# A change to a kernel

A Trainium2 kernel in raw Bass. Each change is traced through the code before it is run; then its result is given, and at the end why.

## The inputs

From the reference program:

~~~python
D_MODEL = 1024
BATCH = 1
SEQ = 1024
DEPTH = 2
DEC_BATCH = 8
DEC_SEQ = 8
PAST_LEN = 8192
PAGE_SIZE = 128
N_HEADS = 4
DQK = D_MODEL // (2 * N_HEADS)
DV = D_MODEL // N_HEADS
QK_WIDTH = N_HEADS * DQK
V_WIDTH = N_HEADS * DV
GATE_RANK = 16
GATE_TAU = 16.0
D_FF = -(-8 * D_MODEL // (3 * 256)) * 256
CHUNK = 64
EPS = 1e-6
FORGET_BIAS = 3.0
N_MLSTM = (DEPTH + 1) // 2
N_GLA = DEPTH // 2
MLSTM_IN = 2 * QK_WIDTH + 2 * V_WIDTH + 2 * N_HEADS
GLA_IN = 2 * QK_WIDTH + 2 * V_WIDTH + GATE_RANK
SPLIT_MAIN = [QK_WIDTH, 2 * QK_WIDTH, 2 * QK_WIDTH + V_WIDTH, 2 * QK_WIDTH + 2 * V_WIDTH]
kernel_name = "hybrid_mlstm_gla_decoder_step"
_drawn_inputs = setup_inputs
def setup_inputs(seed: int = 0) -> dict:
    key = jax.random.key(seed)
    ks = jax.random.split(key, 24)
    f32 = jnp.float32
    nrm = lambda k, shape, s: jax.random.normal(k, shape, f32) * s
    gain = lambda k, shape: 1.0 + nrm(k, shape, 0.05)
    return {
        "x_prompt": nrm(ks[0], (BATCH, SEQ, D_MODEL), 1.0),
        "x_sample": nrm(ks[1], (DEC_BATCH, DEC_SEQ, D_MODEL), 1.0),
        "state_mlstm_C": nrm(ks[2], (N_MLSTM, DEC_BATCH, N_HEADS, DQK, DV), 0.1),
        "state_mlstm_n": nrm(ks[3], (N_MLSTM, DEC_BATCH, N_HEADS, DQK), 0.5),
        "state_mlstm_m": nrm(ks[4], (N_MLSTM, DEC_BATCH, N_HEADS), 1.0),
        "state_gla_S": nrm(ks[5], (N_GLA, DEC_BATCH, N_HEADS, DQK, DV), 0.1),
        "g_pre_mix": gain(ks[6], (DEPTH, D_MODEL)),
        "g_post_mix": gain(ks[7], (DEPTH, D_MODEL)),
        "g_pre_ffn": gain(ks[8], (DEPTH, D_MODEL)),
        "g_post_ffn": gain(ks[9], (DEPTH, D_MODEL)),
        "w_in_mlstm": nrm(ks[10], (N_MLSTM, D_MODEL, MLSTM_IN), D_MODEL ** -0.5),
        "b_i_mlstm": nrm(ks[11], (N_MLSTM, N_HEADS), 0.1),
        "b_f_mlstm": FORGET_BIAS + nrm(ks[12], (N_MLSTM, N_HEADS), 0.5),
        "g_head_mlstm": gain(ks[13], (N_MLSTM, V_WIDTH)),
        "w_out_mlstm": nrm(ks[14], (N_MLSTM, V_WIDTH, D_MODEL), V_WIDTH ** -0.5),
        "w_in_gla": nrm(ks[15], (N_GLA, D_MODEL, GLA_IN), D_MODEL ** -0.5),
        "w_gate2_gla": nrm(ks[16], (N_GLA, GATE_RANK, QK_WIDTH), GATE_RANK ** -0.5),
        "b_gate_gla": nrm(ks[17], (N_GLA, QK_WIDTH), 0.1),
        "g_head_gla": gain(ks[18], (N_GLA, V_WIDTH)),
        "w_out_gla": nrm(ks[19], (N_GLA, V_WIDTH, D_MODEL), V_WIDTH ** -0.5),
        "w_ffn_gate": nrm(ks[20], (DEPTH, D_MODEL, D_FF), D_MODEL ** -0.5),
        "w_ffn_up": nrm(ks[21], (DEPTH, D_MODEL, D_FF), D_MODEL ** -0.5),
        "w_ffn_down": nrm(ks[22], (DEPTH, D_FF, D_MODEL), D_FF ** -0.5),
    }
def setup_inputs(seed=0):
    import zlib
    import numpy as np
    out = dict(_drawn_inputs(seed))
    spreads = {}
    factors = {}
    for name, (base, spread) in spreads.items():
        noise = np.random.default_rng([zlib.crc32(name.encode()), seed]).standard_normal(out[name].shape)
        drawn = base * np.exp(spread * noise) if base else spread * noise
        out[name] = __import__('jax').numpy.asarray(drawn.astype(out[name].dtype))
    for name, factor in factors.items():
        out[name] = (out[name] * factor).astype(out[name].dtype)
    return out
~~~

## The kernel

This version passes the check below. Parts that the changes do not touch are left out, as marked.

~~~python
from contextlib import ExitStack
import numpy as np
import concourse.bass as bass
from concourse import mybir
F32 = mybir.dt.float32
F32R = mybir.dt.float32r
U32 = mybir.dt.uint32
ALU = mybir.AluOpType
ACT = mybir.ActivationFunctionType
P = 128
D = 1024
KD = D // P
SEQ = 1024
NB, DS = 8, 8
TS = NB * DS
T = SEQ + TS
L = 128
NC = SEQ // L
H = 4
# ... lines 20 to 24 left out
QK_SCALE = float(P) ** -0.5
# ... lines 26 to 30 left out
NT = (512, 576)
# ... lines 32 to 40 left out
NPROJ = 25
NW = 3
class Unit:
    def __init__(self, kind, layer, blk, i, j=0):
# ... lines 45 to 50 stand in the diff
class Norm:
    def __init__(self, n, sub, blk, mixed):
        self.n, self.sub, self.blk, self.mixed = n, sub, blk, mixed
        self.post = None if sub < 0 else (V_POST_MIX if sub % 2 == 0 else V_POST_FFN) + KD * (sub // 2)
        self.pre = None if sub == 3 else (V_PRE_MIX if sub % 2 else V_PRE_FFN) + KD * ((sub + 1) // 2)
class Plan:
    def __init__(self):
        self.units = []
        self.at = {}
        self.norms = [Norm(n, *f) for n, f in enumerate((
            (-1, 0, 0), (-1, 1, 0), (0, 0, 4), (0, 1, 9), (1, 0, 9), (2, 0, 13), (1, 1, 13), (2, 1, 18), (3, 0, 18), (3, 1, 18)))]
# ... lines 62 to 83 left out
        self.at[u.kind, u.layer, u.blk, u.i, u.j] = len(self.units)
# ... lines 85 to 91 left out
    def ffn(self, layer, blk):
        U = lambda kind, i, j=0: Unit(kind, layer, blk, i, j)
# ... lines 94 to 96 left out
        return out + [U("D", PAIRS - 1, 0), U("D", PAIRS - 1, 1)]
    def banks(self):
        at, n = 0, 0
# ... lines 100 to 106 stand in the diff
                mine = range(at, at + NG[u.blk])
                vacated = {}
                for b in mine:
                    if held[b]:
                        vacated[held[b][0]] = max(vacated.get(held[b][0], 0), held[b][1])
                counts[by] += 1
                u.groups.append(Group(n, at, vacated, counts[by]))
                for b in mine:
                    held[b] = (by, counts[by])
                at = (at + NG[u.blk]) % 4
                n += 1
    def tag(self, unit, *tag):
        self.units[unit].tags.append(tag)
def schedule(plan):
    at, units = plan.at, plan.units
# ... lines 122 to 126 left out
    def norm(sub, blk, u, posts=(), pres=()):
# ... lines 128 to 133 left out
        if pres:
            u = beside(u + 1)
            tag(u, "rstd", n, 1)
        for k0, k1 in pres:
            u = beside(u + 1)
            tag(u, "pre", n, k0, k1)
        return u
    ones = [(k, k + 1) for k in range(KD)]
# ... lines 142 to 147 stand in the diff
        u += 1
    tag(u, "rstd", 1, 1)
    for k0, k1 in twos:
        u += 1
        tag(u, "pre", 1, k0, k1)
# ... lines 153 to 241 left out
def order(plan):
    count = {"sum": 0, "rstd": 0, "post": 0, "pre": 0}
    N = plan.norms
    seen = []
    def take(what, n):
        count[what] += 1
        if n not in seen:
# ... lines 249 to 255 stand in the diff
            N[n].sum0 = take("sum", n)
        if u.kind == "D" and u.i == PAIRS - 1 and u.j == 0:
            n = plan.norm[2 * u.layer + 1, u.blk].n
            N[n].sum0 = take("sum", n)
        for t in u.tags:
            if t[0] == "sumx" and t[2] == 0:
                N[t[1]].sum1 = take("sum", t[1])
            if t[0] == "rstd":
# ... lines 264 to 273 left out
def wait(eng, sem, value):
    if value > 0:
        eng.wait_ge(sem, value)
# ... lines 277 to 279 left out
def memory(nc, ctx):
    g = Program()
    g.ps = ctx.enter_context(nc.psum_tensor("ps", [P, 8, 512], F32))
    def sb(name, shape, dt=F32):
        return ctx.enter_context(nc.sbuf_tensor(name, shape, dt))
    g.region = sb("region", [P, REGION // 4])
    base = nc.sbuf_base - REGION
    g.HH = [sb(f"HH{b}", [P, KD, NT[b]], F32R) for b in range(2)]
    g.HL = [sb(f"HL{b}", [P, KD, NT[b]], F32R) for b in range(2)]
    g.Y = [sb(f"Y{b}", [P, KD, NT[b]]) for b in range(2)]
# ... lines 290 to 294 left out
    g.E = sb("evicted", [P, 3, NT[1]])
# ... lines 296 to 298 left out
    g.avg = sb("avg", [P, P])
    g.vec = sb("vec", [P, NVEC])
    g.eps = sb("eps", [P, 1])
    g.mask = sb("mask", [P, L])
    g.mask8 = sb("mask8", [TS, TS])
    g.bmr = sb("batch_rows", [TS, NB])
    g.lmask = sb("level_masks", [P, NLV + 1, L], U32)
    g.reset = sb("reset", [P, L + TS])
    g.negi = sb("negi", [H, H])
    g.bi = sb("bias_if", [H, 2])
    g.W2 = sb("w_gate2", [16, H * P])
    g.NAT = sb("per_token", [P, NC + 1, 3 * H])
    g.DEC = sb("decay", [P, NC + NB, H])
    g.MP = sb("m_before", [H, NC + NB])
    g.DL = sb("declog", [H, NC + NB])
    g.DD = sb("decdiag", [H, NC + NB, H])
    g.NS = sb("n_columns", [P, (NB + 1) * H])
# ... lines 316 to 318 left out
    at = {"n": 0, "m": 0, "l": 0}
# ... lines 320 to 327 left out
    n.xs = piece("n", "xs", [P, KD, NT[1]])
    n.R = piece("n", "rstd", [P, NT[1]])
    n.acc = piece("n", "sum", [P, NT[1]])
# ... lines 331 to 349 left out
    x.KD = piece("l", "k_decayed", [P, H, L])
# ... lines 351 to 360 left out
    g.PT = nc.dram_tensor("proj_scratch", [28, P, T], F32, kind="Internal").ap()
    g.UW = nc.dram_tensor("row_scratch", [2, H, T], F32, kind="Internal").ap()
    g.XD = nc.dram_tensor("x_scratch", [KD, P, T], F32, kind="Internal").ap()
    return g
# ... lines 365 to 371 stand in the diff
    "masked", "decays", "q_ready", "k_ready", "scores", "k_copied", "v_copied", "num", "kv", "small", "sq_ready",
    "ln_ready", "est", "yn", "state_added", "y_turned", "y_gated", "y_hi", "y_lo",
    "args", "level_exp", "level_ready", "level_done", "merged", "eb", "kd_arg", "kd_exp", "kd_ready", "cleared",
# ... lines 375 to 381 stand in the diff
    for name, n in RINGS:
        s[name] = [nc.alloc_semaphore(f"{name}{j}") for j in range(n)]
    every = [x for v in s.values() for x in (v if isinstance(v, list) else [v])]
    ps = g.ps
# ... lines 386 to 388 left out
    def bank(b, blk):
        return ps[:, b:b + NG[blk], 0:GW[blk]]
    def toks(blk):
        return slice(T0[blk], T0[blk] + NT[blk])
# ... lines 393 to 408 left out
    before = None
    for u in units:
        u.hid0 = n_hid
        if u.kind in "PG":
            u.after_p = u.kind == "G" and before == "P"
            before = u.kind
# ... lines 415 to 423 left out
    for u in units:
        if u.kind == "P" and u.i >= 17:
            gained += 1
            u.gained = gained
    def unit(kind, layer, blk, i, j=0):
        return units[plan.at[kind, layer, blk, i, j]]
    rstds_before = {}
    n = 1
    for i, u in enumerate(units):
        for t in u.tags:
            rstds_before[i, t] = n
            if t[0] == "rstd":
                n += 1
    def rstds_by(layer, blk):
        first = CHUNKS[blk][0]
        name = "ma" if layer == 0 else "la"
        return next(v for (i, t), v in rstds_before.items() if t == (name, first) and units[i].layer == layer)
    SUM = lambda i, k: 8 * i + k
    with nc.Block() as block:
        @block.sync
        def _(sp):
            def load(n):
                u = units[n]
                wait(sp, s["w_lo"], n - NW + 1)
                sp.dma_start(g.wst[:, n % NW, :], weight(u)).then_inc(s["w_landed"][n % NW], 16)
# ... lines 449 to 455 stand in the diff
                    sp.wait_ge(s["x_stored"], 16 * (6 + KD))
                wait(sp, s["y_lo"], N.mixed)
                src = a["xT"] if N.sub <= 0 else g.XD
                sp.dma_start(g.n.xs[:, :, 0:NT[b]], src[:, :, toks(b)].rearrange("k p t -> p k t")
                             ).then_inc(s["xs_landed"], 16)
            def post(n, k0, k1):
                N = norms[n]
                b = N.blk
                if N.pre is None:
                    for k in range(k0, k1):
                        sp.wait_ge(s["x_added"], SUM(N.post0, k + 1))
                        sp.dma_start(a["yT"][k, :, toks(b)], g.n.xs[:, k, 0:NT[b]]).then_inc(
                            s["x_stored" if N.blk == 0 else "y_stored"], 16)
                elif k1 == KD:
                    sp.wait_ge(s["x_added"], SUM(N.post0, KD))
                    sp.dma_start(g.XD[:, :, toks(b)].rearrange("k p t -> p k t"), g.n.xs[:, :, 0:NT[b]]
                                 ).then_inc(s["x_stored"], 16)
            def evicted(u):
                if u.kind != "P" or u.i == 0:
                    return
# ... lines 476 to 482 stand in the diff
                for j in range(3):
                    sp.wait_ge(s["stored"][j], 16 * unit("P", layer, blk, i).stores[j])
            def rows(blk, j):
                if j != 2:
                    return
                Y = g.Y[blk]
                sp.wait_ge(s["gate_dve"], 13 * blk + 8)
                sp.dma_start(g.UW[0, :, toks(blk)], Y[0:H, 5, :]).then_inc(s["rows_stored"], 16)
                sp.wait_ge(s["gate_act"], 5 * blk + 4)
                sp.dma_start(g.UW[1, :, toks(blk)], Y[0:H, 2, :]).then_inc(s["rows_stored"], 16)
                if blk:
                    sp.dma_start(a["m_prompt"], Y[0:H, 4, 511:512]).then_inc(s["m_stored"], 16)
# ... lines 495 to 517 left out
            def region_free(layer, blk):
                n = {(0, 0): 1, (0, 1): 2, (1, 0): 4, (1, 1): 6}[layer, blk]
                sp.wait_ge(s["norm_lo"], SUM(norms[n].pre0, 8))
# ... lines 521 to 537 left out
            def lgate(blk, h):
                sp.wait_ge(s["b_cum"], 4 * blk + h + 1)
                sp.dma_start(g.PT[24 + h, :, toks(blk)], g.Y[blk][:, 3 + h, :]).then_inc(s["b_stored"], 16)
# ... lines 541 to 566 left out
            def c_load(layer, st):
                half, b = divmod(st, NB)
                if 4 * layer + st // 4:
                    sp.wait_ge(s["c_stored"][st % 4], 16 * (4 * layer + st // 4))
                src = C_in[layer].rearrange("l b h d v -> (l b) d h v")[b, :, 2 * half:2 * half + 2, :]
                CS = (g.x if layer else g.m).CS
                sp.dma_start(CS[:, st % 4, :, 0:DV], src).then_inc(s["c_landed"][st % 4], 16)
            def state_out(layer):
                sp.wait_ge(s["state_added"], NC * (layer + 1))
                dst = a["S_prompt" if layer else "C_prompt"].rearrange("l b h d v -> (l b d) h v")
                sp.dma_start(dst, g.C[:, :, 0:DV]).then_inc(s["outs"], 16)
# ... lines 578 to 589 left out
            def ss(layer, st):
                half, b = divmod(st, NB)
                sp.wait_ge(s["b_added"], 16 * layer + st + 1)
                dst = C_out[layer].rearrange("l b h d v -> (l b) d h v")[b, :, 2 * half:2 * half + 2, :]
                CS = (g.x if layer else g.m).CS
                sp.dma_start(dst, CS[:, st % 4, :, 0:DV]).then_inc(s["c_stored"][st % 4], 16)
                if st >= 1 and st + 3 < 16:
                    c_load(layer, st + 3)
            def sh(layer, half):
                if layer == 0 and half:
                    sp.wait_ge(s["n_saved"], 17)
                    sp.dma_start(a["n_out"], g.NS[:, :]).then_inc(s["outs"], 16)
# ... lines 602 to 623 stand in the diff
                    load(n + 3)
                evicted(u)
                for t in u.tags:
                    if t[0] in steps:
                        steps[t[0]](*t[1:])
            sp.wait_ge(s["y_stored"], 16 * KD)
            sp.wait_ge(s["x_stored"], 16 * (6 + KD))
            sp.wait_ge(s["outs"], 48)
# ... lines 632 to 638 stand in the diff
                whi, wlo = g.whi[:, n % NW, :], g.wlo[:, n % NW, :]
                W = GW[blk]
                for q, k in enumerate(ks):
                    if ready is not None:
                        pe.wait_ge(s["norm_lo"], ready + q + 1)
                    for m, (w, x) in enumerate(((wlo, hi), (whi, hi), (whi, lo))):
                        for t in range(NG[blk]):
                            mm = pe.matmul(ps[:, grp.bank + t, 0:W], wsl(w, k), x[:, k, t * W:(t + 1) * W],
                                           start=(q == 0 and m == 0), stop=(q == len(ks) - 1 and m == 2))
                mm.then_inc(s["groups"], 1)
            def free(grp):
                for by, count in grp.vacated.items():
                    pe.wait_ge(s["left_act" if by == "act" else "left_dve"], count)
            def dense(n, u):
                b = u.blk
                pe.wait_ge(s["w_lo"], n + 1)
                if u.kind == "D":
                    if u.j == 0:
                        pe.wait_ge(s["hid_lo_ready"], unit("U", u.layer, b, 2 * u.i + 1).hid)
# ... lines 658 to 670 left out
            def rstd(n, which):
                N = norms[n]
                i, r = (N.sum1, N.rstd1) if which else (N.sum0, N.rstd0)
                b = N.blk
                pe.wait_ge(s["summed"], SUM(i, 8))
                wait(pe, s["rstd_steps"], 5 * r)
                wait(pe, s["y_gated"], N.mixed)
                for t in range(NG[b]):
                    mm = pe.matmul(ps[:, M0 + t, 0:GW[b]], g.avg[:, :], g.n.acc[:, t * GW[b]:(t + 1) * GW[b]],
                                   start=True, stop=True)
                mm.then_inc(s["means"], 1)
            def mgates(blk, j):
                if j != 3:
                    return
                Y = g.Y[blk]
# ... lines 686 to 695 left out
            def ma(c):
                n = SIZE(c)
                if c in (0, 4):
                    pe.wait_ge(s["rstd_steps"], 5 * rstds_by(0, BLOCK(c)))
# ... lines 700 to 747 left out
            def lgate(blk, h):
                b = blk
                Y = g.Y[b]
                if h == 0:
                    pe.wait_ge(s["left_act"], unit("P", 1, b, 0).groups[0].ev)
# ... lines 753 to 759 left out
            def la(c):
                n = SIZE(c)
                if c in (0, 4):
                    pe.wait_ge(s["rstd_steps"], 5 * rstds_by(1, BLOCK(c)))
# ... lines 764 to 813 left out
            def ss(layer, st):
# ... lines 815 to 832 left out
                pe.wait_ge(s["c_landed"][st % 4], 16 * (4 * layer + st // 4 + 1))
# ... lines 834 to 836 left out
                for i in range(2):
                    mm = pe.matmul(ps[0:TS, M0 + i, 0:W], x.QB[:, st % 2, i, :], x.CS[:, st % 4, i, :],
                                   start=False, stop=(b == NB - 1))
                mm.then_inc(s["b_inter"], 1)
                pe.wait_ge(s["kb"], i0 + 1)
                wait(pe, s["b_added"], i0)
                for i in range(2):
                    mm = pe.matmul(ps[:, M0 + 2 + i, 0:W], x.KB[:, st % 2, i, :], x.V[0:TS, 2 * half + i, :],
                                   start=True, stop=True)
# ... lines 846 to 854 stand in the diff
                        steps[t[0]](*t[1:])
        @block.scalar
        def _(act):
            table = {"now": None}
            def exps():
                if table["now"] != "exp":
                    act.preload_act_table_set("natural_log_exp_and_others")
                    table["now"] = "exp"
            def hi(n):
                act.wait_ge(s["w_landed"][n % NW], 16 * (n // NW + 1))
                if n >= NW:
                    act.wait_ge(s["groups"], units[n - NW].groups[-1].n + 1)
                act.activation(g.whi[:, n % NW, :], g.wst[:, n % NW, :], ACT.Copy).then_inc(s["w_hi"], 1)
            def square(i, k, src, b):
                j = SUM(i, k)
                wait(act, s["summed"], j - 1)
                dst = g.n.sq[:, j % 2, 0:NT[b]]
                act.activation(grouped(dst, b) if src.shape != dst.shape else dst, src, ACT.Square
                               ).then_inc(s["squared"], 1)
            def evict(u):
# ... lines 875 to 880 stand in the diff
                                       ).then_inc(s["left_act"], 1)
                        return
                    wait(act, s["stored"][u.slot], 16 * u.before[u.slot])
                    wait(act, s["hid_lo_ready"], u.hid0)
                    func, scale = ACT.Copy, 1.0
                    if (u.layer == 0 and 5 <= u.i < 9) or (u.layer == 1 and 1 <= u.i < 5):
                        scale = QK_SCALE
# ... lines 888 to 890 left out
                    act.activation(grouped(g.E[:, u.slot, 0:NT[b]], b), bank(grp.bank, b), func, scale=scale
                                   ).then_inc(s["left_act"], 1)
                elif u.kind == "W":
                    grp = u.groups[0]
                    N = plan.norm[2 * u.layer, b]
                    act.wait_ge(s["groups"], grp.n + 1)
# ... lines 897 to 905 left out
                    act.activation(grouped(g.Y[b][:, u.i, :], b), bank(grp.bank, b), ACT.Copy).then_inc(s["left_act"], 1)
                elif u.kind == "G":
                    grp = u.groups[0]
                    c = u.i % 2
                    act.wait_ge(s["groups"], grp.n + 1)
                    if u.after_p:
                        for j in range(3):
                            act.wait_ge(s["stored"][j], 16 * u.stores[j])
                    if u.i < 2:
                        wait(act, s["hid_lo_ready"], u.hid0 - u.i)
                    else:
                        act.wait_ge(s["left_dve"], unit("U", u.layer, b, u.i - 2).groups[0].ev)
                    act.activation(grouped(g.E[:, c, 0:NT[b]], b), bank(grp.bank, b), ACT.Silu).then_inc(s["left_act"], 1)
                    table["now"] = "silu"
                elif u.kind == "U":
                    act.wait_ge(s["left_dve"], u.groups[0].ev)
                    act.activation(g.hh[:, u.i % 2, 0:NT[b]], g.E[:, 2, 0:NT[b]], ACT.Copy).then_inc(s["hid_hi_ready"], 1)
                elif u.i == PAIRS - 1:
                    N = plan.norm[2 * u.layer + 1, b]
                    for q in range(4):
                        act.wait_ge(s["left_dve"], u.groups[q].ev)
# ... lines 927 to 933 stand in the diff
                N = norms[n]
                r = N.rstd1 if which else N.rstd0
                b = N.blk
                exps()
                act.wait_ge(s["means"], r + 1)
                act.activation(grouped(g.n.acc[:, 0:NT[b]], b), bank(M0, b), ACT.Ln, bias=g.eps[:, 0:1]
                               ).then_inc(s["rstd_steps"], 1)
                act.wait_ge(s["rstd_steps"], 5 * r + 1)
                act.activation(g.n.R[:, 0:NT[b]], g.n.acc[:, 0:NT[b]], ACT.Exp, scale=-0.5).then_inc(s["rstd_steps"], 1)
            def post(n, k0, k1):
                N = norms[n]
                if N.pre is None:
                    return
                for k in range(k0, k1):
                    act.wait_ge(s["x_added"], SUM(N.post0, k + 1))
                    square(N.sum1, k, g.n.xs[:, k, 0:NT[N.blk]], N.blk)
            def pre(n, k0, k1):
                N = norms[n]
                b = N.blk
                for k in range(k0, k1):
                    act.wait_ge(s["normed"], SUM(N.pre0, k + 1))
                    act.activation(g.HH[b][:, k, :], g.n.t[:, k % 2, 0:NT[b]], ACT.Copy).then_inc(s["norm_hi"], 1)
            def mgates(blk, j):
                Y = g.Y[blk]
                d, e = 13 * blk, 5 * blk
                if j == 0:
                    exps()
                    act.wait_ge(s["gate_dve"], d + 3)
                    act.activation(Y[0:H, 3, :], Y[0:H, 2, :], ACT.Abs).then_inc(s["gate_act"], 1)
                    act.wait_ge(s["gate_act"], e + 1)
                    act.activation(Y[0:H, 3, :], Y[0:H, 3, :], ACT.Exp, scale=-1.0).then_inc(s["gate_act"], 1)
                    act.wait_ge(s["gate_act"], e + 2)
                    act.activation(Y[0:H, 3, :], Y[0:H, 3, :], ACT.Ln, bias=1.0).then_inc(s["gate_act"], 1)
                elif j == 2:
                    exps()
                    act.wait_ge(s["gate_dve"], d + 10)
                    act.activation(Y[0:H, 2, :], Y[0:H, 2, :], ACT.Exp).then_inc(s["gate_act"], 1)
# ... lines 971 to 1015 left out
            def rms(n, h0, h1, sq, ln, est, count):
# ... lines 1017 to 1020 left out
                act.activation(g.SM[0:n, 5, h0:h1], g.SM[0:n, 4, h0:h1], ACT.Exp, scale=-0.5).then_inc(est, 1)
            def y_high(c, layer):
                n, b = SIZE(c), BLOCK(c)
                TT = (g.x if layer else g.m).TT
                if c in (0, 4):
                    act.wait_ge(s["groups"], unit("P", layer, b, 24).groups[0].n + 1)
                act.wait_ge(s["y_gated"], 9 * layer + c + 1)
                act.activation(g.HH[b][:, :, AT(c):AT(c) + n], TT[:, :, 0:n], ACT.Copy).then_inc(s["y_hi"], 1)
            def me(c):
                y_high(c, 0)
            def lgate(blk, h):
                Y = g.Y[blk]
# ... lines 1033 to 1036 left out
                act.activation(grouped(Y[:, 1, :], blk), bank(M0 + 2, blk), ACT.Abs,
                               bias=g.vec[:, V_BGATE + h:V_BGATE + h + 1]).then_inc(s["z_abs"], 1)
                act.wait_ge(s["z_abs"], i + 1)
                act.activation(Y[:, 1, :], Y[:, 1, :], ACT.Exp, scale=-1.0).then_inc(s["z_log"], 1)
                act.wait_ge(s["z_log"], 2 * i + 1)
                act.activation(Y[:, 1, :], Y[:, 1, :], ACT.Ln, bias=1.0).then_inc(s["z_log"], 1)
# ... lines 1043 to 1050 left out
            def lx(c):
# ... lines 1052 to 1061 left out
                act.activation(x.QW[:, :, 0:n], B, ACT.Exp, scale=ITAU).then_inc(s["eb"], 1)
                act.wait_ge(s["kd_arg"], c + 1)
                act.activation(x.KD[:, :, 0:n], x.KD[:, :, 0:n], ACT.Exp, scale=ITAU).then_inc(s["kd_exp"], 1)
# ... lines 1065 to 1068 left out
            def la(c):
# ... lines 1070 to 1072 left out
                act.activation(x.KW[0:n, :, :], heads(2)[0:n], ACT.Copy).then_inc(s["k_copied"], 1)
# ... lines 1074 to 1087 left out
            def sh(layer, half):
# ... lines 1089 to 1096 left out
                for q in range(2):
                    h = 2 * half + q
                    scale = 1.0 if layer else g.SM[0:TS, 2, h:h + 1]
                    ins = act.activation(x.YN[0:TS, h, :], ps[0:TS, M0 + q, 0:DV], ACT.Square, scale=scale,
                                         accum_out=g.SM[0:TS, 3, h:h + 1])
                ins.then_inc(s["half_sq"], 1)
                rms(TS, 2 * half, 2 * half + 2, s["half_sq"], s["half_ln"], s["half_est"], i + 1)
# ... lines 1104 to 1121 stand in the diff
            def lo(n):
                dve.wait_ge(s["w_hi"], n + 1)
                dve.tensor_tensor(g.wlo[:, n % NW, :], g.wst[:, n % NW, :], g.whi[:, n % NW, :].bitcast(F32),
                                  ALU.subtract).then_inc(s["w_lo"], 1)
            def add_square(i, k, b):
                j = SUM(i, k)
                acc, sq = g.n.acc[:, 0:NT[b]], g.n.sq[:, j % 2, 0:NT[b]]
                dve.wait_ge(s["squared"], j + 1)
                if k == 0:
                    dve.tensor_copy(acc, sq).then_inc(s["summed"], 1)
                else:
                    dve.wait_ge(s["summed"], j)
# ... lines 1134 to 1141 stand in the diff
                elif u.kind == "W":
                    add_square(plan.norm[2 * u.layer, b].sum0, u.i, b)
                elif u.kind == "U":
                    grp = u.groups[0]
                    pr = g.E[:, 2, 0:NT[b]]
                    dve.wait_ge(s["groups"], grp.n + 1)
                    dve.wait_ge(s["left_act"], unit("G", u.layer, b, u.i).groups[0].ev)
                    wait(dve, s["hid_lo_ready"], u.hid - 1)
                    dve.tensor_tensor(grouped(pr, b), bank(grp.bank, b), grouped(g.E[:, u.i % 2, 0:NT[b]], b), ALU.mult
                                      ).then_inc(s["left_dve"], 1)
                    dve.wait_ge(s["hid_hi_ready"], u.hid)
                    dve.tensor_tensor(g.hl[:, u.i % 2, 0:NT[b]], pr, g.hh[:, u.i % 2, 0:NT[b]].bitcast(F32),
                                      ALU.subtract).then_inc(s["hid_lo_ready"], 1)
                elif u.kind == "D":
                    N = plan.norm[2 * u.layer + 1, b]
                    for q, grp in enumerate(u.groups):
# ... lines 1158 to 1160 left out
                        Y = grouped(g.Y[b][:, m, :], b)
                        dve.wait_ge(s["groups"], grp.n + 1)
                        if u.i == 0:
                            dve.tensor_copy(Y, bank(grp.bank, b)).then_inc(s["left_dve"], 1)
                        else:
                            dve.tensor_tensor(Y, bank(grp.bank, b), Y, ALU.add).then_inc(s["left_dve"], 1)
# ... lines 1167 to 1170 left out
            def sumx(n, k0, k1):
                for k in range(k0, k1):
                    add_square(norms[n].sum1, k, norms[n].blk)
            def rstd(n, which):
                N = norms[n]
                r = N.rstd1 if which else N.rstd0
                b = N.blk
                acc, R = g.n.acc[:, 0:NT[b]], g.n.R[:, 0:NT[b]]
                dve.wait_ge(s["rstd_steps"], 5 * r + 2)
                dve.scalar_tensor_tensor(acc, R, -0.5, R, ALU.mult, ALU.mult).then_inc(s["rstd_steps"], 1)
                dve.wait_ge(s["rstd_steps"], 5 * r + 3)
# ... lines 1182 to 1194 stand in the diff
                                             ).then_inc(s["scaled"], 1)
                    dve.wait_ge(s["scaled"], SUM(N.post0, k + 1))
                    dve.tensor_tensor(xs, xs, Y, ALU.add).then_inc(s["x_added"], 1)
                if N.pre is not None:
                    for k in range(k0, k1):
                        add_square(N.sum1, k, b)
            def pre(n, k0, k1):
                N = norms[n]
                b = N.blk
                R = g.n.R[:, 0:NT[b]]
                def low(k):
                    dve.wait_ge(s["norm_hi"], SUM(N.pre0, k + 1))
                    dve.tensor_tensor(g.HL[b][:, k, :], g.n.t[:, k % 2, 0:NT[b]], g.HH[b][:, k, :].bitcast(F32),
                                      ALU.subtract).then_inc(s["norm_lo"], 1)
                for k in range(k0, k1):
                    wait(dve, s["norm_lo"], SUM(N.pre0, k - 1))
                    dve.scalar_tensor_tensor(g.n.t[:, k % 2, 0:NT[b]], g.n.xs[:, k, 0:NT[b]],
                                             g.vec[:, N.pre + k:N.pre + k + 1], R, ALU.mult, ALU.mult
                                             ).then_inc(s["normed"], 1)
                    if k > k0:
                        low(k - 1)
                low(k1 - 1)
            def mgates(blk, j):
                Y = g.Y[blk]
# ... lines 1219 to 1227 left out
                    return row[:, 0:512].rearrange("p (c t) -> p c t", t=L)
                def by_batch(row):
                    return row[:, 512:576].rearrange("p (c t) -> p c t", t=DS)
                MPc = g.MP[:, c0:c0 + 4]
# ... lines 1232 to 1238 stand in the diff
                elif j == 1:
                    if blk == 0:
                        dve.memset(g.MP[:, 0:1], 0.0)
                    dve.wait_ge(s["gate_act"], 5 * blk + 3)
                    step(dve.scalar_tensor_tensor(Z, Z, 0.0, T1, ALU.min, ALU.subtract))
                    for q in range(4):
                        ins = dve.tensor_tensor_scan(T1[:, q * L:(q + 1) * L], g.reset[0:H, 0:L], Z[:, q * L:(q + 1) * L],
                                                     0.0, ALU.mult, ALU.add)
# ... lines 1247 to 1288 left out
            def ma(c):
# ... lines 1290 to 1299 left out
                dve.tensor_tensor(A, A, mask[:, :].unsqueeze(1).to_broadcast([n, H, n]), ALU.add).then_inc(s["masked"], 1)
                dve.wait_ge(s["wi_landed"], 16 * (c + 1))
                dve.wait_ge(s["qk_landed"], 16 * (c + 1))
                dve.tensor_tensor(m.QW[:, :, 0:n], m.QK[:, 0:H, 0:n], m.QW[:, :, 0:n], ALU.mult).then_inc(s["q_ready"], 1)
                dve.wait_ge(s["s_ready"], c + 1)
                dve.wait_ge(s["decays"], c + 1)
                dve.tensor_tensor(A, heads(3, n)[0:n], A, ALU.mult).then_inc(s["scores"], 1)
            def denominator(n, c, den, h0, h1, sem, base):
                SM = lambda r: g.SM[0:n, r, h0:h1]
                dve.tensor_copy(SM(0), den).then_inc(sem, 1)
                dve.wait_ge(sem, base + 1)
                dve.scalar_tensor_tensor(SM(1), SM(0), -1.0, SM(0), ALU.mult, ALU.max).then_inc(sem, 1)
# ... lines 1312 to 1315 left out
            def mb(c):
# ... lines 1317 to 1320 left out
                SM = lambda r: g.SM[:, r, :]
# ... lines 1322 to 1325 left out
            def scale_rows(n, h0, h1, sem, base):
                SM = lambda r: g.SM[0:n, r, h0:h1]
                dve.tensor_scalar(SM(6), SM(3), 1.0 / DV, EPS, ALU.mult, ALU.add)
                dve.tensor_tensor(SM(2), SM(2), SM(5), ALU.mult)
                dve.scalar_tensor_tensor(SM(7), SM(5), -0.5, SM(5), ALU.mult, ALU.mult).then_inc(sem, 1)
                dve.wait_ge(sem, base + 1)
                dve.tensor_tensor(SM(6), SM(7), SM(6), ALU.mult).then_inc(sem, 1)
                dve.wait_ge(sem, base + 2)
                dve.scalar_tensor_tensor(SM(7), SM(6), 1.5, SM(2), ALU.add, ALU.mult).then_inc(sem, 1)
# ... lines 1335 to 1341 left out
            def y_gate(c, layer):
# ... lines 1343 to 1350 left out
                dve.tensor_tensor(g.HL[b][:, :, AT(c):AT(c) + n], TT, g.HH[b][:, :, AT(c):AT(c) + n].bitcast(F32),
                                  ALU.subtract).then_inc(s["y_lo"], 1)
            def me(c):
                y_gate(c, 0)
            def lgate(blk, h):
                Y = g.Y[blk]
                i = 4 * blk + h
                dve.wait_ge(s["z_ready"], i + 1)
                dve.tensor_scalar(grouped(Y[:, 2, :], blk), bank(M0 + 2, blk), g.vec[:, V_BGATE + h:V_BGATE + h + 1], 0.0,
                                  ALU.add, ALU.min).then_inc(s["z_min"], 1)
                dve.wait_ge(s["z_log"], 2 * i + 2)
                dve.wait_ge(s["z_min"], i + 1)
                dve.tensor_tensor(Y[:, 2, :], Y[:, 2, :], Y[:, 1, :], ALU.subtract).then_inc(s["b_summed"], 1)
# ... lines 1364 to 1373 left out
            def level_args(c, v0, v1):
                x, n = g.x, SIZE(c)
                B = x.QK[:, 2 * H:3 * H, 0:n]
                for v in range(v0, v1):
# ... lines 1378 to 1384 left out
                    dve.tensor_tensor(halves(X, w, 1), halves(B, w, 1), mid, ALU.subtract).then_inc(s["args"], 1)
# ... lines 1386 to 1396 left out
            def lx(c):
# ... lines 1398 to 1416 left out
                dve.tensor_tensor(x.QW[:, :, 0:n], x.QW[:, :, 0:n], q, ALU.mult).then_inc(s["q_ready"], 1)
                dve.wait_ge(s["kd_exp"], c + 1)
                dve.tensor_tensor(x.KD[:, :, 0:n], x.KD[:, :, 0:n], k, ALU.mult).then_inc(s["kd_ready"], 1)
# ... lines 1420 to 1457 left out
            def gla_rows(n, h0, h1, sem, base):
                SM = lambda r: g.SM[0:n, r, h0:h1]
                dve.tensor_scalar(SM(6), SM(3), 1.0 / DV, EPS, ALU.mult, ALU.add)
                dve.scalar_tensor_tensor(SM(7), SM(5), -0.5, SM(5), ALU.mult, ALU.mult).then_inc(sem, 1)
                dve.wait_ge(sem, base + 1)
                dve.tensor_tensor(SM(6), SM(7), SM(6), ALU.mult).then_inc(sem, 1)
                dve.wait_ge(sem, base + 2)
                dve.scalar_tensor_tensor(SM(7), SM(6), 1.5, SM(5), ALU.add, ALU.mult).then_inc(sem, 1)
# ... lines 1466 to 1468 left out
            def prepare(layer, st):
# ... lines 1470 to 1476 left out
                if not layer:
                    wait(dve, s["b_inter"], i0 - 3)
                    col = b * H + 2 * half
                    dve.tensor_copy(x.CS[:, st % 4, :, DV:DV + 1], g.NS[:, col:col + 2].unsqueeze(2)).then_inc(s["n_ready"], 1)
# ... lines 1481 to 1492 left out
            def ss(layer, st):
# ... lines 1494 to 1509 left out
                if not layer:
                    dve.wait_ge(s["b_added"], i0 + 1)
                    col = b * H + 2 * half
                    dve.tensor_copy(g.NS[:, col:col + 2].unsqueeze(2), x.CS[:, st % 4, :, DV:DV + 1]).then_inc(s["n_saved"], 1)
            def sh(layer, half):
# ... lines 1515 to 1519 left out
                else:
# ... lines 1521 to 1525 left out
                    if half:
                        dve.wait_ge(s["state_added"], NC)
                        dve.tensor_copy(g.NS[:, NB * H:].unsqueeze(2), g.C[:, :, DV:DV + 1]).then_inc(s["n_saved"], 1)
                for q in range(2):
                    ins = dve.tensor_scalar(x.YN[0:TS, h0 + q, :], ps[0:TS, M0 + q, 0:DV], g.SM[0:TS, 7, h0 + q:h0 + q + 1],
                                            None, ALU.mult)
                ins.then_inc(s["half_yn"], 1)
# ... lines 1533 to 1550 stand in the diff
OUTS = [("yT", (KD, P, T)), ("C_prompt", (1, 1, 4, 128, 256)), ("n_out", (P, (NB + 1) * H)), ("m_prompt", (H, 1)),
        ("S_prompt", (1, 1, 4, 128, 256)), ("C_sample", (1, 8, 4, 128, 256)), ("m_sample", (H, NB)),
        ("S_sample", (1, 8, 4, 128, 256))]
def constants():
# ... lines 1555 to 1559 left out
    after = np.where(s <= l, 0.0, NEG).astype(f)
# ... lines 1561 to 1571 left out
def layout(v):
# ... lines 1573 to 1580 left out
        for at, part in extra:
# ... lines 1582 to 1590 left out
    vec = np.concatenate([np.asarray(v[n]).reshape(-1, P) for n in (
# ... lines 1592 to 1625 left out
~~~

## The check

Each version is built for the chip and then run in the instruction-level simulator with its race detector on. The run must end, and the outputs must be finite and agree with the reference within bounds. A version can fail by a data race, a semaphore race, a deadlock, NaN or inf, wrong values, a read of memory that it has not written, or a refusal by the build. The simulator fills memory that was never written with NaN and refuses most reads of bytes that still belong to an earlier tile. The race detector takes semaphore waits and drains, with what follows from them, as order. Queue order serves between TensorE's matmuls and transposes, except in the row-tile case below; on another engine it does not order a compute instruction's write after an earlier compute instruction's read, whatever the distance. It also counts as data races, when nothing orders them, two engines on one PSUM bank and 32-partition quadrant, reads included; two matmuls from different row tiles of one tiling mode into one bank and quadrant; and two Pool instructions in which different Q7 cores both read or both write the same 16 partitions, the cores being counted from each operand's start partition. A wait on an engine's compute instruction covers its earlier compute instructions. Most reads of SBUF or PSUM bytes last written under another tensor's name are refused, padding included.

## Change 1, to the kernel above

~~~diff
--- before.py
+++ after.py
@@ -45,6 +45,7 @@
         self.kind, self.layer, self.blk, self.i, self.j = kind, layer, blk, i, j
         self.groups = []
         self.tags = []
+        self.late = kind == "P" and layer == 0 and blk == 0
 class Group:
     def __init__(self, n, bank, vacated, ev):
         self.n, self.bank, self.vacated, self.ev = n, bank, vacated, ev
@@ -100,7 +101,7 @@
         counts = {"act": 0, "dve": 0}
         held = [None] * 4
         for u in self.units:
-            by = "dve" if u.kind in "UD" else "act"
+            by = "dve" if u.kind in "UD" or u.late else "act"
             for _ in range(4 if u.kind == "D" else 1):
                 if u.blk and at % 2:
                     at = (at + 1) % 4
@@ -142,6 +143,7 @@
     twos = [(k, k + 2) for k in range(0, KD, 2)]
     fours = [(0, 4), (4, 8)]
     mgates = ("mg1", "mg2", "mg3", "mg4")
+    tag(at["P", 0, 0, 1, 0], "rstd", 0, 1)
     u = at["P", 0, 0, 3, 0]
     for k0, k1 in twos:
         tag(u, "sumx", 1, k0, k1)
@@ -249,7 +251,7 @@
             seen.append(n)
         assert seen[-1] == n and n == len(seen) - 1, (what, n, seen)
         return count[what] - 1
-    N[0].sum1, N[0].rstd1, N[0].pre0 = take("sum", 0), take("rstd", 0), take("pre", 0)
+    N[0].sum1, N[0].pre0 = take("sum", 0), take("pre", 0)
     for u in plan.units:
         if u.kind == "W" and u.i == 0:
             n = plan.norm[2 * u.layer, u.blk].n
@@ -365,7 +367,7 @@
 SEMS = (
     "w_hi", "w_lo", "groups", "left_act", "left_dve", "gained", "hid_hi_ready", "hid_lo_ready",
     "consts", "xs_landed", "x_stored", "squared", "summed", "means", "rstd_steps", "scaled", "x_added", "normed",
-    "norm_hi", "norm_lo",
+    "norm_hi", "norm_lo", "consts_first", "scaled_late", "opened",
     "gate_dve", "gate_act", "nat_turned", "nat_copied", "rows_stored", "m_stored", "z_ready", "z_min", "z_abs",
     "z_log", "b_summed", "b_cum", "b_stored",
     "qk_landed", "vt_landed", "u_landed", "wi_landed", "o_landed", "zeroed", "s_zeroed", "s_ready", "k_turned", "v_turned",
@@ -375,7 +377,7 @@
     "n_ready", "qb_zeroed", "qb", "kb", "b_inter", "b_state", "b_added", "n_saved", "half_yn", "half_sq", "half_ln", "half_est",
     "half_small", "outs", "y_stored",
 )
-RINGS = (("w_landed", NW), ("stored", 3), ("c_landed", 4), ("c_stored", 4))
+RINGS = (("w_landed", NW), ("x_landed", KD), ("stored", 3), ("c_landed", 4), ("c_stored", 4))
 def program(nc, g, plan, a):
     units, norms = plan.units, plan.norms
     s = {name: nc.alloc_semaphore(name) for name in SEMS}
@@ -449,7 +451,9 @@
             def xload(n):
                 N = norms[n]
                 b = N.blk
-                if n and norms[n - 1].pre is not None:
+                if n == 1:
+                    sp.wait_ge(s["summed"], SUM(norms[0].sum1, KD))
+                if norms[n - 1].pre is not None:
                     sp.wait_ge(s["norm_lo"], SUM(norms[n - 1].pre0, 8))
                     wait(sp, s["x_stored"], 16 * max(0, n - 2))
                 if n == 9:
@@ -476,7 +480,7 @@
                 if u.i >= 17:
                     sp.wait_ge(s["gained"], u.gained)
                 else:
-                    sp.wait_ge(s["left_act"], u.groups[0].ev)
+                    sp.wait_ge(s["left_dve" if u.late else "left_act"], u.groups[0].ev)
                 sp.dma_start(g.PT[u.i - 1, :, toks(u.blk)], g.E[:, u.slot, 0:NT[u.blk]]
                              ).then_inc(s["stored"][u.slot], 16)
             def landed(layer, blk, i):
@@ -602,22 +606,20 @@
             steps = {"xload": xload, "post": post, "mload": mload, "mb": mb, "md": md, "lg": lgate, "lload": lload,
                      "lb": lb, "ma": ma, "l2": l2, "ss": ss, "sh": sh, "mg3": rows}
             load(0)
-            xload(0)
-            sp.dma_start(g.avg[:, :], a["c_avg"]).then_inc(s["consts"], 16)
-            sp.dma_start(g.eps[:, :], a["c_eps"]).then_inc(s["consts"], 16)
-            sp.dma_start(g.vec[:, :], a["vectors"]).then_inc(s["consts"], 16)
+            sp.dma_start(g.vec[:, :], a["vectors"]).then_inc(s["consts_first"], 16)
+            for k in range(KD):
+                sp.dma_start(g.n.xs[:, k, 0:NT[0]], a["xT"][k, :, toks(0)]).then_inc(s["x_landed"][k], 16)
             load(1)
+            sp.dma_start(g.avg[:, :], a["c_avg"]).then_inc(s["consts_first"], 16)
+            sp.dma_start(g.eps[:, :], a["c_eps"]).then_inc(s["consts_first"], 16)
+            load(2)
             for ap, src in ((g.ident, "c_ident"), (g.ones, "c_ones"), (g.mask, "c_causal"), (g.mask8, "c_causal8"),
-                            (g.bmr, "c_batch_rows"), (g.lmask, "c_levels"), (g.reset, "c_reset"), (g.negi, "c_negi"),
-                            (g.bi, "bias_if"), (g.W2, "w_gate2"), (g.NS, "n_in"), (g.MP, "m_in")):
-                dst = ap[:, 0:NB * H] if src == "n_in" else ap[:, NC:NC + NB] if src == "m_in" else ap
-                if src == "c_levels":
-                    sp.dma_start(g.lmask[:, :, :], a[src]).then_inc(s["consts"], 16)
-                elif src in ("n_in", "m_in"):
-                    sp.dma_start(dst, a[src]).then_inc(s["consts"], 16)
-                else:
-                    sp.dma_start(ap[:, :], a[src]).then_inc(s["consts"], 16)
-            load(2)
+                            (g.bmr, "c_batch_rows"), (g.reset, "c_reset"), (g.negi, "c_negi"), (g.bi, "bias_if"),
+                            (g.W2, "w_gate2")):
+                sp.dma_start(ap[:, :], a[src]).then_inc(s["consts"], 16)
+            sp.dma_start(g.lmask[:, :, :], a["c_levels"]).then_inc(s["consts"], 16)
+            sp.dma_start(g.NS[:, 0:NB * H], a["n_in"]).then_inc(s["consts"], 16)
+            sp.dma_start(g.MP[:, NC:NC + NB], a["m_in"]).then_inc(s["consts"], 16)
             xload(1)
             for n, u in enumerate(units):
                 if n + 3 < len(units):
@@ -632,7 +634,7 @@
             sp.wait_ge(s["m_stored"], 32)
             for j in range(4):
                 sp.wait_ge(s["c_stored"][j], 16 * 8)
-        CONSTS = 15
+        CONSTS = 12
         @block.tensor
         def _(pe):
             def products(hi, lo, n, wsl, ks, grp, blk, ready=None):
@@ -846,9 +848,10 @@
                 mm.then_inc(s["b_state"], 1)
             steps = {"rstd": rstd, "mg4": mgates, "ma": ma, "mb": mb, "md": md, "me": me, "lg": lgate, "la": la,
                      "l1": l1, "l2": l2, "lb": lb, "le": le, "ss": ss}
-            pe.wait_ge(s["consts"], 16 * CONSTS)
-            rstd(0, 1)
+            pe.wait_ge(s["consts_first"], 48)
             for n, u in enumerate(units):
+                if n == 4:
+                    pe.wait_ge(s["consts"], 16 * CONSTS)
                 dense(n, u)
                 for t in u.tags:
                     if t[0] in steps:
@@ -875,6 +878,13 @@
                 b = u.blk
                 if u.kind == "P":
                     grp = u.groups[0]
+                    if u.late:
+                        if u.i >= 17:
+                            E = g.E[:, u.slot, 0:NT[b]]
+                            act.wait_ge(s["left_dve"], grp.ev)
+                            act.activation(E, E, ACT.Sigmoid).then_inc(s["opened"], 1)
+                            table["now"] = "gate"
+                        return
                     act.wait_ge(s["groups"], grp.n + 1)
                     if u.i == 0:
                         act.activation(grouped(g.Y[b][:, 0, :], b), bank(grp.bank, b), ACT.Copy
@@ -927,7 +937,7 @@
                         square(N.sum0, 4 * u.j + q, g.Y[b][:, 4 * u.j + q, :], b)
             def sumx(n, k0, k1):
                 N = norms[n]
-                act.wait_ge(s["xs_landed"], 16 * (n + 1))
+                act.wait_ge(s["xs_landed"], 16 * n)
                 for k in range(k0, k1):
                     square(N.sum1, k, g.n.xs[:, k, 0:NT[N.blk]], N.blk)
             def rstd(n, which):
@@ -1104,18 +1114,25 @@
             steps = {"sumx": sumx, "rstd": rstd, "post": post, "pre": pre, "mg1": mgates, "mg3": mgates, "mg4": mgates,
                      "ma": ma, "mb": mb, "me": me, "lg": lgate, "lx": lx, "la": la, "l1": l1, "lb": lb, "le": le,
                      "sh": sh}
-            act.wait_ge(s["consts"], 16 * CONSTS)
             hi(0)
-            sumx(0, 0, KD)
+            act.wait_ge(s["consts_first"], 48)
+            for k in range(KD):
+                act.wait_ge(s["x_landed"][k], 16)
+                x = g.n.xs[:, k, 0:NT[0]]
+                act.activation(g.HH[0][:, k, :], x, ACT.Copy, scale=g.vec[:, norms[0].pre + k:norms[0].pre + k + 1]
+                               ).then_inc(s["norm_hi"], 1)
+                square(norms[0].sum1, k, x, 0)
             hi(1)
-            rstd(0, 1)
-            pre(0, 0, KD)
             for n, u in enumerate(units):
+                if n == 4:
+                    act.wait_ge(s["consts"], 16 * CONSTS)
                 if n + 2 < len(units):
                     hi(n + 2)
+                if n == 0:
+                    rstd(0, 1)
                 evict(u)
                 for t in u.tags:
-                    if t[0] in steps:
+                    if t[0] in steps and t[:2] != ("rstd", 0):
                         steps[t[0]](*t[1:])
         @block.vector
         def _(dve):
@@ -1134,8 +1151,23 @@
                     dve.tensor_tensor(acc, acc, sq, ALU.add).then_inc(s["summed"], 1)
             def evict(n, u):
                 b = u.blk
+                if u.late:
+                    grp, R0 = u.groups[0], g.Y[0][:, 6, :]
+                    dve.wait_ge(s["groups"], grp.n + 1)
+                    if u.i == 0:
+                        dve.wait_ge(s["rstd_steps"], 5)
+                        dve.tensor_tensor(g.Y[0][:, 0, :], ps[:, grp.bank, :], R0, ALU.mult).then_inc(s["left_dve"], 1)
+                        return
+                    wait(dve, s["stored"][u.slot], 16 * u.before[u.slot])
+                    E = g.E[:, u.slot, 0:NT[0]]
+                    scale = QK_SCALE if 5 <= u.i < 9 else 1.0
+                    dve.scalar_tensor_tensor(E, ps[:, grp.bank, :], scale, R0, ALU.mult, ALU.mult
+                                             ).then_inc(s["left_dve"], 1)
                 if u.kind == "P" and u.i >= 17:
-                    dve.wait_ge(s["left_act"], u.groups[0].ev)
+                    if u.late:
+                        dve.wait_ge(s["opened"], u.i - 16)
+                    else:
+                        dve.wait_ge(s["left_act"], u.groups[0].ev)
                     E = g.E[:, u.slot, 0:NT[b]]
                     j = V_HEAD[u.layer] + u.i - 17
                     dve.tensor_scalar(E, E, g.vec[:, j:j + 1], None, ALU.mult).then_inc(s["gained"], 1)
@@ -1182,13 +1214,14 @@
                 dve.scalar_tensor_tensor(grouped(acc, b), bank(M0, b), EPS, grouped(acc, b), ALU.add, ALU.mult
                                          ).then_inc(s["rstd_steps"], 1)
                 dve.wait_ge(s["rstd_steps"], 5 * r + 4)
-                dve.scalar_tensor_tensor(R, acc, 1.5, R, ALU.add, ALU.mult).then_inc(s["rstd_steps"], 1)
+                out = R if n else g.Y[0][:, 6, :]
+                dve.scalar_tensor_tensor(out, acc, 1.5, R, ALU.add, ALU.mult).then_inc(s["rstd_steps"], 1)
                 dve.wait_ge(s["rstd_steps"], 5 * r + 5)
             def post(n, k0, k1):
                 N = norms[n]
                 b = N.blk
                 R = g.n.R[:, 0:NT[b]]
-                dve.wait_ge(s["xs_landed"], 16 * (n + 1))
+                dve.wait_ge(s["xs_landed"], 16 * n)
                 for k in range(k0, k1):
                     Y, xs = g.Y[b][:, k, :], g.n.xs[:, k, 0:NT[b]]
                     dve.scalar_tensor_tensor(Y, Y, g.vec[:, N.post + k:N.post + k + 1], R, ALU.mult, ALU.mult
@@ -1232,7 +1265,7 @@
                 MPb = g.MP[:, NC:NC + NB]
                 last_c, last_b = slice(L - 1, 512, L), slice(512 + DS - 1, 576, DS)
                 if j == 0:
-                    dve.wait_ge(s["left_act"], unit("P", 0, blk, 0).groups[0].ev)
+                    dve.wait_ge(s["left_act" if blk else "left_dve"], unit("P", 0, blk, 0).groups[0].ev)
                     step(dve.tensor_scalar(I, GP, g.bi[:, 0:1], None, ALU.add))
                     step(dve.tensor_copy(Z, Y[32:32 + H, 0, :]))
                     step(dve.tensor_scalar(Z, Z, g.bi[:, 1:2], None, ALU.add))
@@ -1533,18 +1566,25 @@
             steps = {"sumx": sumx, "rstd": rstd, "post": post, "pre": pre, "mg1": mgates, "mg2": mgates, "mg3": mgates,
                      "mg4": mgates, "ma": ma, "mb": mb, "md": md, "me": me, "lg": lgate, "lx": lx, "l1": l1, "l2": l2,
                      "lb": lb, "le": le, "ss": ss, "sh": sh}
-            dve.wait_ge(s["consts"], 16 * CONSTS)
             lo(0)
-            sumx(0, 0, KD)
+            dve.wait_ge(s["consts_first"], 48)
+            for k in range(KD):
+                dve.wait_ge(s["norm_hi"], k + 1)
+                j = norms[0].pre + k
+                dve.scalar_tensor_tensor(g.HL[0][:, k, :], g.n.xs[:, k, 0:NT[0]], g.vec[:, j:j + 1],
+                                         g.HH[0][:, k, :].bitcast(F32), ALU.mult, ALU.subtract).then_inc(s["norm_lo"], 1)
+                add_square(norms[0].sum1, k, 0)
             lo(1)
-            rstd(0, 1)
-            pre(0, 0, KD)
             for n, u in enumerate(units):
+                if n == 4:
+                    dve.wait_ge(s["consts"], 16 * CONSTS)
                 if u.kind != "D" and n + 2 < len(units):
                     lo(n + 2)
+                if n == 0:
+                    rstd(0, 1)
                 evict(n, u)
                 for t in u.tags:
-                    if t[0] in steps:
+                    if t[0] in steps and t[:2] != ("rstd", 0):
                         steps[t[0]](*t[1:])
     nc.clear_and_free_semaphores(every)
     nc.all_engine_barrier()
~~~

### Trace

1. The hunks in order.
- `Unit.late`: marks layer 0, block 0 P units.
- `banks`: late groups are counted under "dve".
- `schedule`: new tag `("rstd", 0, 1)` on unit P,0,0,1.
- `order`: N[0].rstd1 is no longer taken by hand.
- `SEMS`/`RINGS`: `consts_first`, `scaled_late`, `opened`, `x_landed[8]`.
- `xload`: waits on `summed` for n == 1; xload(0) goes.
- `evicted`: late stores wait on `left_dve`.
- Sync prologue: reordered; x arrives as 8 DMAs; CONSTS 15 to 12.
- PE prologue: `rstd(0, 1)` goes; the consts wait moves to n == 4.
- ACT: late evictions go, Sigmoid in place; `xs_landed` becomes 16*n; new prologue; rstd(0, 1) runs at n == 0.
- DVE: late evictions with R0 = Y[0][:, 6, :]; rstd 0 writes R0; `mgates` wait; new prologue.

2. Constants. The list of (ap, src) pairs has ident, ones, mask, mask8, bmr, reset, negi, bi, W2, which is 9, then lmask, NS and MP, so 12. That equals CONSTS. `consts_first` gets vec, avg, eps: 48. Every waiter asks the full 48, so partial completion of several DMAs on one semaphore misleads nobody. The new reads of `vec`, `avg` and `eps` follow that wait.

3. Prologue on ACT and DVE. For k = 0: `x_landed[0]` at 16, ACT writes HH[0][:, 0], increments `norm_hi`, then squares with j = 0. DVE waits `norm_hi` 1, writes HL, increments `norm_lo`, then add_square waits `squared` 1. For k = 2, ACT's square waits `summed` >= 1, which DVE gives after k = 0. For k = 7, `summed` >= 6. No cycle. ACT `scale=` takes a [P, 1] fp32 slice, which the Trainium skill allows as a per-partition pointer.

4. Does xload(1) overwrite xs while block 0 still reads it? It waits `summed` 8 (all squares read) and `norm_lo` 8 (all HL reads, and through `norm_hi` the HH copies). That read is closed. `xs_landed` then counts 16 after xload(1), matching 16*n for n = 1.

5. First trips of the unit loop. PE: dense(0) waits `w_lo` 1 and `norm_lo`; dense(1) waits `w_lo` 2, given by `lo(1)` before DVE's loop; then the tag runs `rstd(0, 1)`, waits `summed` 8 and increments `means`. ACT at n = 0: `hi(2)`, then `rstd(0, 1)` waiting `means` 1. DVE at n = 0: `lo(2)` waits `w_hi` 3, given; then rstd waits `rstd_steps` 2. PE's groups 0 and 1 use fresh banks with nothing vacated. This start does not hang, and `rstd_steps` reaches 5.

6. Late eviction. Block 0 has NT 512 and `NG` matching one bank per group, so `ps[:, grp.bank, :]` and R0 are both [P, 512]. Unit 0 waits `rstd_steps` 5, so R0 is written. One PSUM input per DVE instruction holds. For i >= 17: DVE writes E and increments `left_dve`; ACT waits that, Sigmoid in place, `opened`; DVE waits `opened` i - 16 (1 at i = 17, 8 at i = 24), multiplies and gives `gained`. Each late unit increments `left_dve` once, as `banks` counts it. The SP store waits `left_dve` or `gained`. Closed on the printed lines.

7. Order counters. `take("sum", 0)` and `take("pre", 0)` put 0 in `seen`; the tag on unit 1 takes rstd 0 before the norm 1 tags of unit 3, so the assert holds; the assignment for "rstd" is in left-out lines, but its test `if t[0] == "rstd":` is printed. Rstd 0 thus gets index 0, so `5 * r` is 0.

8. Who else counts rstd tags? `program` has `rstds_before = {}` with `n = 1`, and for each tag `rstds_before[i, t] = n`, then `if t[0] == "rstd": n += 1`. The 1 stood for the rstd(0, 1) done by hand before the loop. No hunk touches these lines. Now the new tag on unit 1 raises n to 2 by itself. Does that make rstds_by one too large?

9. By hand, at PE's `ma(0)`: the wait is `pe.wait_ge(s["rstd_steps"], 5 * rstds_by(0, BLOCK(c)))`. Suppose K rstd tags, the new one excluded, stand before the tag ("ma", 0). Old: rstds_by = 1 + K, and PE had issued 1 + K rstds. New: rstds_by = 1 + 1 + K, while PE has issued 1 + K, since the by-hand call is gone and the tag replaces it. With K = 1 (norm 1's rstd) the wait is 15 instead of 10.

10. Can `rstd_steps` reach that value while PE stands in ma(0)? Each rstd adds five: two by ACT, three by DVE. ACT's first one follows `act.wait_ge(s["means"], r + 1)`, and `means` rises only at PE's `mm.then_inc(s["means"], 1)` in `rstd`. PE runs units and tags in the same order that `rstds_before` counted, so the rstd with index 1 + K comes after ma(0) on PE's own stream. `rstd_steps` stops at 5 * (1 + K), and PE asks 5 * (2 + K). PE's wait is never met; the other engines, once out of work that PE has fed, stop behind it.

11. Does ma(0) escape the wait? `if c in (0, 4):` includes c = 0. The `la` path has the same excess, later.

12. Other places. Row 6 of Y[0] against the `mgates` rows: printed uses are rows 0, 2, 3, 4, 5 on few partitions; the remaining ones are left out and decide nothing here. R reuse by rstd 1: ACT's Exp follows `means` 2, and PE's rstd waits `rstd_steps` 5 first, so the DVE reads of R are finished. `scaled_late` is allocated and unused, which is harmless.

13. Weighing. The prologue, late evictions and xs reuse show no printed race that would come sooner. The wait at ma(0) asks for five more steps than can exist, on every schedule, so the run should stop there for ever.

Verdict before the run: it deadlocks (chance of passing: 4 in 100).

### Result

The version deadlocked.

~~~text
DeadlockException: Deadlock detected!
simulate(): machine quiescent with 10 timeline(s) still parked — deadlock:
  Core 0: DVE waits for ACT, ACT waits for DVE.
  Core 0: DVE is stuck at I-21907 (TensorTensor, kernel.py:1240): norm_hi (Sem118) is 8 and must be >= 9. ACT I-18629 (Activation, kernel.py:965) would add 1, but ACT is stuck at it; 55 more instructions would add to it.
  Core 0: ACT is stuck at I-18629 (Activation, kernel.py:965): normed (Sem117) is 2 and must be >= 9. DVE I-21916 (TensorScalarPtr, kernel.py:1244) would add 1, but comes 5 instructions after I-21907, where DVE is stuck; 53 more instructions would add to it.
  Core 0: PL is stuck at I-26663 (EventSemaphore, just before kernel.py:1589): barrier_Pool_Activation_PE_DVE_SP_gather (Sem96) is 0 and must be >= 4. ACT I-26654 (Drain, just after kernel.py:952) would add 1, but comes 2060 instructions after I-18629, where ACT is stuck; 7 more instructions would add to it.
  Core 0: SP is stuck at I-147 (DMACopy, kernel.py:484): left_dve (Sem104) is 9 and must be >= 10. DVE I-21914 (TensorScalarPtr, kernel.py:1164) would add 1, but comes 4 instructions after I-21907, where DVE is stuck
~~~

## Trying a fix

DVE, in `low` for norm 1, needs `norm_hi` 9 and sees 8; ACT, in `pre`, needs `normed` 9 and sees 2. The message lists four of ten parked timelines. The new ACT and DVE prologues replace `pre(0, 0, KD)`, raising `norm_hi` and `norm_lo` eight times but `normed` never. `take("pre", 0)` still makes norm 1's `pre0` 1, so ACT asks 8 * 1 + 0 + 1 = 9; DVE's two products give 2, and `low(0)` waits for ACT. Only ACT's `normed` wait must drop norm 0's eight: lowering `pre0` would spoil the other two counts. Steps 8 to 10 found another slip, reached later: `rstds_before` starts at 1, although norm 0's rstd is now a tag. It must start at 0.

~~~diff
--- before.py
+++ after.py
@@ -431,5 +431,5 @@
         return units[plan.at[kind, layer, blk, i, j]]
     rstds_before = {}
-    n = 1
+    n = 0
     for i, u in enumerate(units):
         for t in u.tags:
@@ -962,5 +962,5 @@
                 b = N.blk
                 for k in range(k0, k1):
-                    act.wait_ge(s["normed"], SUM(N.pre0, k + 1))
+                    act.wait_ge(s["normed"], SUM(N.pre0 - 1, k + 1))
                     act.activation(g.HH[b][:, k, :], g.n.t[:, k % 2, 0:NT[b]], ACT.Copy).then_inc(s["norm_hi"], 1)
             def mgates(blk, j):
~~~

Norm 1 now asks `normed` 1 to 8, exactly its own products, and later norms are shifted by the same eight. `ma(0)` and `la` ask five steps for each rstd that PE has issued, so both waits can be met. The remaining risk lies in left-out lines: a `left_act` wait on a late unit's `ev`, or a gate step that uses row 6 of `Y[0]` while R0 is live. Neither shows in print, so a pass is the likelier outcome. Chance of passing: 77 in 100.

The patched version passed the check.

The pass confirms that the waits now fit the increments, and the patch cures the fault; the patched version was not run on a chip. No order is added and no part of the change is given up. "Only ACT's `normed` wait must drop" is too strong: eight `normed` increments in the prologue would balance the count too. The `n = 0` hunk was not run alone. The forecast's worries over left-out lines did not come true.

## Why change 1 failed

A wait needs enough increments that can still come: the rule rests on the code, and the Trainium skill's page on debugging hangs names unsatisfiable semaphore waits, so a chip would hang too (not run). Before the change, `pre(0, 0, KD)` supplied norm 0's eight. For `rstds_before`, a call counted by its tag must not also be counted by the starting value.

The trace in hindsight. The outcome was reached by a wrong first cause: steps 8 to 10 decided it on `rstds_before`, while the run stopped at `normed`.

Step 13 is false: "the run should stop there for ever" placed the stop at PE's wait in `ma(0)`, but ACT and DVE stopped on each other in `pre` of norm 1. Step 10's last clause, that the other engines stop behind PE, is false for the same reason. Steps 3 to 5 followed `norm_hi`, `norm_lo` and `rstd_steps` but did not count `normed`.

The excess in `rstds_before` is real by the printed arithmetic, though no run reached it alone; in the patched version `n = 0` lets the new tag supply the count. Step 9's K = 1 is an assumption, because most tag placement is left out. Step 12 left row 6 open; the patched version passed the check with that use of row 6 unchanged.

To carry over. When a change moves a call out of a counted series, recount every semaphore that the removed call incremented against each remaining wait computed from the series index, as well as any counter whose starting value stood for that call.
